# A change to a kernel

A Trainium2 kernel in raw Bass. Each change is traced through the code before it is run; then its result is given, and at the end why.

## The inputs

From the reference program:

~~~python
D_MODEL = 2048
BATCH = 1
SEQ = 512
DEPTH = 1
N_MEM = 256
N_MIXERS = 2
EXPAND = 2
INNER = EXPAND * D_MODEL
XA_HEADS = 4
XA_WIDTH = INNER // 4
XA_DIM = XA_WIDTH // XA_HEADS
MIX_WIDTH = INNER - XA_WIDTH
DN_HEAD_DIM = 128
DN_V_HEADS = MIX_WIDTH // DN_HEAD_DIM
DN_QK_HEADS = DN_V_HEADS // 2
DN_QK_WIDTH = DN_QK_HEADS * DN_HEAD_DIM
DN_CONV = 4
DN_CHUNK = 64
DN_MIX_COLS = 2 * DN_QK_WIDTH + MIX_WIDTH + 2 * DN_V_HEADS
DN_PROJ = DN_MIX_COLS + XA_WIDTH + INNER
SB_HEAD_DIM = 128
SB_HEADS = MIX_WIDTH // SB_HEAD_DIM
SB_BLOCK = 128
SB_MIX_COLS = 3 * MIX_WIDTH
SB_PROJ = SB_MIX_COLS + XA_WIDTH + INNER
EPS = 1e-6
PE_DIM = 256
MIX_WIDTH_2 = D_MODEL
ML_WIDTH = MIX_WIDTH_2 // 2
ML_HEADS = 4
ML_DV = ML_WIDTH // ML_HEADS
ML_DQK = ML_DV // 2
ML_QK = ML_HEADS * ML_DQK
ML_CONV = 4
ML_CHUNK = 64
HG_WIDTH = MIX_WIDTH_2 - ML_WIDTH
HG_EXPAND = 128
HG_HEADS = HG_WIDTH // HG_EXPAND
HG_DV = HG_WIDTH // HG_HEADS
HG_FDIM = HG_HEADS * HG_EXPAND
HG_CHUNK = 64
def setup_inputs(seed=0):
    out = dict(first_inputs(seed))
    for name, value in second_inputs(seed + 1).items():
        if name != "x":
            out[name + "_2"] = value
    return out
def setup_inputs(seed=0):
    import zlib
    import numpy as np
    out = dict(_drawn_inputs(seed))
    spreads = {}
    factors = {'norm_g': 3.185,
     'mem_norm_g': 8.0,
     'xa_q_norm_g': 8.0,
     'xa_k_norm_g': 8.0,
     'dn_out_norm_g': 20.991,
     'conv_b_2': 40.007,
     'ml_b_i_2': 64.0,
     'ml_norm_w_2': 49.296,
     'hg_norm_w_2': 28.896,
     'pe_norm_w_2': 200.0,
     'norm_w_2': 3.724,
     'hg_lb_2': 5.308,
     'p_2': 7.054,
     'w_pg_2': 8.0,
     'w_pe_2': 7.05}
    for name, (base, spread) in spreads.items():
        noise = np.random.default_rng([zlib.crc32(name.encode()), seed]).standard_normal(out[name].shape)
        drawn = base * np.exp(spread * noise) if base else spread * noise
        out[name] = __import__('jax').numpy.asarray(drawn.astype(out[name].dtype))
    for name, factor in factors.items():
        out[name] = (out[name] * factor).astype(out[name].dtype)
    return out
~~~

## The kernel

This version passes the check below. Parts that the changes do not touch are left out, as marked.

~~~python
from contextlib import ExitStack
import numpy as np
import concourse.bass as bass
from concourse import mybir
F32 = mybir.dt.float32
F32R = mybir.dt.float32r
U32 = mybir.dt.uint32
ALU = mybir.AluOpType
ACT = mybir.ActivationFunctionType
AX = mybir.AxisListType
P = 128
T = 512
D = 2048
KT = D // P
# ... lines 15 to 17 left out
QKH = 12
VH = 2 * QKH
XH = 4
# ... lines 21 to 26 stand in the diff
W_DN = W_XA + 4 * XH
W_OUT = W_DN + 6 * QKH
W_GATE = W_OUT + 2 * KT
W_ML = W_GATE + 1
W_HG = W_ML + 8 * MLH
W_OUT2 = W_HG + 4 * HGH
W_PE = W_OUT2 + KT
W_PG = W_PE + 2
W_END = W_PG + KT
# ... lines 36 to 44 left out
C_NORM2 = _cols(KT)
# ... lines 46 to 49 left out
C_PEN, C_FIN = _cols(KT), _cols(KT)
NPAR = _o[0]
class Steps:
    def __init__(self, eng, sem, pad):
        self.eng, self.sem, self.pad = eng, sem, pad
        self.start, self.loop, self.k, self.last = 0, 0, 0, None
    def did(self, ins, sem=None, value=None):
        if sem is None:
# ... lines 58 to 64 left out
    def settle(self):
        self.eng.sem_inc(self.pad, 1)
    def enter(self, i, per):
        self.start, self.k, self.per, self.last = self.start + self.k, 0, per, None
        self.loop = i * per
        if self.start > 0:
            self.last = (self.sem, self.start + self.loop)
    def leave(self, trips):
        assert self.k == self.per, ("steps in a trip", self.k)
        self.start, self.loop, self.k = self.start + trips * self.per, 0, 0
def tile_at(base, c, i=0, per=0):
    return (base + c) % 2, (base + c) // 2 + (per // 2) * i
def interleave(tiles, steps):
    parts = [("gemm", c, k) for c in range(tiles) for k in range(KT)]
    whole = sum(x[-1] for x in steps)
    order, done, due = [], 0, 0
    for n, part in enumerate(parts):
        while done < len(steps) and due * len(parts) <= n * whole:
            order.append(steps[done])
            due += steps[done][-1]
            done += 1
        order.append(part)
        if part[2] == KT - 1:
            order.append(("evict", part[1]))
    return order + steps[done:]
EARLY = 6
# ... lines 91 to 94 left out
ML_STEPS = [("ml_scores", 30), ("ml_sums", 30), ("ml_out", 40)]
# ... lines 96 to 100 left out
def build(nc, weights, xT, memT, peT, params, consts, out):
    ctx = ExitStack()
    def sb(name, shape, dt=F32):
        return ctx.enter_context(nc.sbuf_tensor(name, shape, dt))
    def sem(name):
        return ctx.enter_context(nc.semaphore(name))
    with ctx:
        w_raw = sb("w_raw", [P, 2, KT, P])
        w_hi = sb("w_hi", [P, 2, KT, P], F32R)
        w_lo = sb("w_lo", [P, 2, KT, P], F32R)
        a_hi = sb("a_hi", [P, KT, T], F32R)
        a_lo = sb("a_lo", [P, KT, T], F32R)
        par = sb("par", [P, NPAR])
        con = sb("con", [P, 4 + 2 * LEVELS, P])
        ones, ident, incl, reset = (con[:, n, :] for n in range(4))
# ... lines 116 to 122 stand in the diff
            return arena[:, start:start + n]
        def halves(start, n=T):
            return at(start, 2 * n).rearrange("p (a t) -> p a t", a=2)
        stage = at(0, 4 * T).rearrange("p (s t) -> p s t", s=4)
        sqr = halves(2048)
        root, rstd = at(3072), at(3584)
        BASE = 4096
# ... lines 130 to 164 left out
        xt = at(BASE, 8192).rearrange("p (k t) -> p k t", k=KT)
        ys = at(BASE + 8192, 8192).rearrange("p (k t) -> p k t", k=KT)
# ... lines 167 to 186 left out
        pe_src = at(20480, 1024).rearrange("p (k t) -> p k t", k=2)
        gemm_ps = [ctx.enter_context(nc.psum_tensor(f"gemm_ps{i}", [P, T], F32)) for i in range(2)]
# ... lines 189 to 191 left out
        y_dram = nc.dram_tensor("y_scratch", [2 * KT, P, T], F32)
        x2_dram = nc.dram_tensor("x2_scratch", [P, KT, T], F32)
# ... lines 194 to 200 stand in the diff
        gemm_done = [sem("gemm_done0"), sem("gemm_done1")]
        evicted = [sem("evicted0"), sem("evicted1")]
        names = ("src_loaded staged act_hi act_lo squared sq_summed root_ready rstd_ready "
# ... lines 204 to 207 left out
                 "t1 t1_sbuf dd lvl rk r_ready u u_sbuf o s_ready o_sq o_sum o_root dy_ready dy_stored gate gc_loaded "
                 "ys_loaded out_ready out_stored "
                 "g_x g_exp g_rowsT mcols_ready ml_stored h_lb h_lbexp x2_stored "
                 "m_conv m_silu m_gated m_gate ml_loaded mvT m_vn m_diff m_expd m_sc m_scd m_den m_num m_dencp m_hd m_sq "
# ... lines 212 to 218 stand in the diff
        def gains(c, n=1):
            return par[:, c:c + n]
# ... lines 221 to 226 left out
        def _(sp):
            for w in range(2):
                sp.dma_start(w_raw[:, w, :, :], weights[w]).then_inc(raw_loaded[w], 16)
            with sp.Fori(0, (W_END + 1) // 2 - 1) as i:
                for w in range(2):
                    sp.wait_ge(cut[w], i + 1)
                    sp.dma_start(w_raw[:, w, :, :], weights[bass.ds(2 * i + 2 + w, 1)].rearrange(
# ... lines 234 to 262 stand in the diff
                slot, n = tile_at(base, c, i, per)
                if k == 0:
                    pe.wait_ge(cut[slot], n + 1)
                    if not (isinstance(n, int) and n == 0):
                        pe.wait_ge(evicted[slot], n)
                if fill is not None:
                    pe.wait_ge(act_lo, CUT_AT[fill] + k + 1)
# ... lines 270 to 274 left out
                if k == KT - 1:
                    last.then_inc(gemm_done[slot], 1)
# ... lines 277 to 292 left out
            pe.wait_ge(evicted[1], W_AB // 2)
# ... lines 294 to 344 left out
            def dn_mix(step, j):
# ... lines 346 to 382 left out
                elif step[0] == "whole":
                    pe.wait_ge(s["t1_sbuf"], (LEVELS - 1) * j + step[1])
                    if step[1] == 1:
                        pe.wait_ge(s["kd_ready"], j + 1)
# ... lines 387 to 450 left out
            def run_sum(q):
                pe.wait_ge(s["sq_acc"], KT * (q - 1))
                pe.matmul(bankA[:, 0, :], ones, root, start=True, stop=True).then_inc(s["run_summed"], 1)
# ... lines 454 to 462 left out
            def ml_mix(step, j):
                if step[0] == "ml_scores":
                    for a in range(2):
                        slot, n = tile_at(W_ML, 6 + a, j, 8)
                        pe.wait_ge(evicted[slot], n + 1)
                    for a in range(2):
                        for n in range(NB):
                            last = pe.transpose(bankB[:, a, n * P:n * P + P], mv[:, a, n * P:n * P + P], ident)
                    last.then_inc(s["mvT"], 1)
                    pe.wait_ge(s["m_silu"], 2 * j + 2)
                    for n in range(NB):
                        o = (bankA, bankC)[n // 2][:, n % 2, n * P:T]
                        last = pe.matmul(o, mc[:, 1, n * P:n * P + P], mc[:, 0, n * P:T], start=True, stop=True)
                    last.then_inc(s["m_sc"], 1)
                elif step[0] == "ml_sums":
                    pe.wait_ge(s["m_scd"], j + 1)
                    pe.wait_ge(s["m_vn"], j + 1)
                    for n in range(NB):
                        last = pe.matmul(bankB[:, 0, n * P:T], ones, m_s[:, n, n * P:T], start=(n == 0),
                                         stop=(n == NB - 1))
                    last.then_inc(s["m_den"], 1)
                    for a in range(2):
                        for n in range(NB):
                            last = pe.matmul(bankC[:, a, n * P:T], m_vn[:, a, n, :], m_s[:, n, n * P:T],
                                             start=(n == 0), stop=(n == NB - 1))
                    last.then_inc(s["m_num"], 1)
                elif step[0] == "ml_out":
                    pe.wait_ge(s["m_sq"], j + 1)
                    for a in range(2):
                        last = pe.matmul(bankA[:, 0, :], ones, sqr[:, a, :], start=(a == 0), stop=(a == 1))
                    last.then_inc(s["m_sum"], 1)
# ... lines 494 to 567 left out
            for t in range(2):
                slot, n = tile_at(W_PE, t)
                pe.wait_ge(cut[slot], n + 1)
                for c in range(8):
                    e = 8 * t + c
                    if t == 0 and c < 2:
                        pe.wait_ge(act_lo, CUT_AT[6] + 2)
                        pe.wait_ge(evicted[c], used_before(W_PE, c))
                    else:
                        pe.wait_ge(s["e_out"], e - 1)
# ... lines 578 to 583 left out
                    if c < 7:
                        last.then_inc(s["e_done"], 1)
                    else:
                        last.then_inc(gemm_done[slot], 1)
            pe.wait_ge(s["h_yr"], HGH)
            run_sum(3)
            pe.wait_ge(s["e_out"], 16)
# ... lines 591 to 599 left out
        def _(v):
            d = Steps(v, dve_step, pad)
            def op(make, *args, sem=None, value=None):
                d.wait()
                d.did(make(*args), sem, value)
# ... lines 605 to 608 left out
            def scaled(dst, base, c, i=0, per=0, width=T, rows=P):
                slot, n = tile_at(base, c, i, per)
# ... lines 611 to 620 stand in the diff
                def product(k):
                    op(v.tensor_scalar, stage[:, k % 4, 0:width], src[:, k, :], gains(gain + k), None, ALU.mult,
                       sem=s["staged"], value=KT * GAINED[f] + k + 1)
                for k in range(blocks):
                    if gain is not None:
                        for kk in ((0, 1, 2) if k == 0 else (k + 2,)):
                            if kk < KT:
                                product(kk)
                    v.wait_ge(act_hi, CUT_AT[f] + k + 1)
# ... lines 630 to 644 stand in the diff
                for e in range(2):
                    op(v.scalar_tensor_tensor, kv[:, 2 * h + e, :], kv[:, 2 * h + e, :], gains(C_XK + e),
                       stage[:, h, 0:M], ALU.mult, ALU.mult, sem=s["kv_norm"] if e else None, value=h + 1)
            v.wait_ge(s["src_loaded"], 32)
# ... lines 649 to 656 left out
            op(v.tensor_scalar, ab[0:VH, 1, :], ab[0:VH, 1, :], 1.0, None, ALU.add, sem=s["ab_x"], value=3)
# ... lines 658 to 664 left out
            op(v.tensor_tensor, ab[0:VH, 1, :].rearrange("p (n t) -> p n t", n=NB),
               gc_rows[:, :, P - 1:P].to_broadcast([VH, NB, P]), gc_rows, ALU.subtract, sem=s["ab_x"], value=4)
# ... lines 667 to 670 left out
            v.wait_ge(s["colsT"], 1)
# ... lines 672 to 678 stand in the diff
                        scaled((xq, xz)[c // 2][:, c % 2, :], W_XA + 4 * h, c)
# ... lines 680 to 704 left out
            def dn_evict(c, g):
                if c < 2:
                    if not (isinstance(g, int) and g == 0):
                        v.wait_ge(s["gate"], 2 * g)
                    scaled(z_in[:, c, :], W_DN, c, g, 6)
                    return
                if c == 2:
                    v.wait_ge(evicted[1], 1)
# ... lines 713 to 715 left out
                    v.tensor_copy(cw, par[:, bass.ds(C_DNCONV + 16 * g, 16)] if not isinstance(g, int)
                                  else par[:, C_DNCONV + 16 * g:C_DNCONV + 16 * g + 16]).then_inc(dve_step, 1)
# ... lines 718 to 726 left out
            def dn_mix(step, j):
# ... lines 728 to 758 left out
                elif step[0] == "transposed":
# ... lines 760 to 771 left out
                    for a in range(2):
                        for n in range(NB):
                            op(v.tensor_scalar, kd[:, a, n, :], bankB[:, 0, n * P:n * P + P],
                               cb[:, n, 2, a:a + 1], None, ALU.mult,
                               sem=s["kd_ready"] if (a, n) == (1, NB - 1) else None, value=j + 1)
# ... lines 777 to 816 left out
                elif step[0] == "head_out":
                    v.wait_ge(s["gate"], 2 * j + 2)
# ... lines 819 to 825 left out
            def dn_trip(g, j, tiles=True, mix=True):
                for step in interleave(6 if tiles else 0, DN_STEPS if mix else []):
                    if step[0] == "evict":
# ... lines 829 to 834 stand in the diff
            with v.Fori(0, QKH - 1) as j:
                d.enter(j, DN_VECTOR_STEPS)
                dn_trip(j + 1, j)
            d.leave(QKH - 1)
            def add_tile(dst, base, c, i=0, per=0, q=None):
                slot, n = tile_at(base, c, i, per)
                v.wait_ge(gemm_done[slot], n + 1)
                op(v.tensor_tensor, dst, gemm_ps[slot][:, :], dst, ALU.add, sem=evicted[slot], value=n + 1)
                if q is not None:
                    add_squares(q, c if per == 0 else 2 * i + 2 + c, c)
            def add_squares(q, k, c):
                done = KT * (q - 2) + k + 1
                v.wait_ge(s["sq_run"], done)
                if isinstance(k, int) and k == 0:
                    op(v.tensor_copy, root, sqr[:, c, :], sem=s["sq_acc"], value=done)
                else:
                    op(v.tensor_tensor, root, root, sqr[:, c, :], ALU.add, sem=s["sq_acc"], value=done)
            for w in range(2):
                v.wait_ge(gemm_done[w], used_before(W_OUT, w))
            for step in interleave(EARLY, DN_STEPS):
                if step[0] == "gemm":
                    if step[1] == 0:
                        k = step[2]
# ... lines 858 to 863 stand in the diff
                        add_tile(xt[:, 0, :], W_OUT, 0)
                    if step[1] > 0:
                        add_tile(xt[:, step[1], :], W_OUT, step[1])
                else:
                    dn_mix(step, QKH - 1)
            v.wait_ge(s["src_loaded"], 48)
# ... lines 870 to 889 stand in the diff
            v.wait_ge(s["h_lbexp"], 1)
            op(v.tensor_scalar, h_tmp, h_tmp, 1.0, None, ALU.add)
            op(v.reciprocal, h_par[:, :, 0], h_tmp)
            op(v.tensor_scalar, h_par[:, :, 1], h_par[:, :, 0], -1.0, 1.0, ALU.mult, ALU.add)
# ... lines 894 to 900 left out
            op(v.tensor_scalar, f1, f1, 1.0, None, ALU.add, sem=s["g_x"], value=2)
# ... lines 902 to 913 left out
            op(v.tensor_tensor, ab[0:MLH, 2, :], ab[0:MLH, 3, :], ab[0:MLH, 4, :], ALU.add, sem=s["g_x"], value=3)
# ... lines 915 to 924 left out
            def ml_evict(c, g):
# ... lines 926 to 939 left out
                for t in range(1, 4):
                    op(v.scalar_tensor_tensor, o, m_raw[:, t:t + T], m_conv[:, tap + t:tap + t + 1], o,
                       ALU.mult, ALU.add, sem=s["m_conv"] if t == 3 else None, value=2 * g + c - 3)
            def ml_mix(step, j):
                if step[0] == "ml_scores":
# ... lines 945 to 953 left out
                    for n in range(NB):
                        op(v.tensor_scalar, m_s[:, n, n * P:T], m_rows[:, 0, n * P:T], m_cb[:, n:n + 1], 0.0,
                           ALU.add, ALU.min, sem=s["m_diff"], value=NB * j + n + 1)
# ... lines 957 to 982 left out
            def ml_trip(g, j, tiles=True, mix=True):
                for step in interleave(8 if tiles else 0, ML_STEPS if mix else []):
                    if step[0] == "evict":
# ... lines 986 to 991 stand in the diff
                       sem=s["m_gated"], value=g + 1)
                d.wait()
            ml_trip(0, None, mix=False)
            with v.Fori(0, MLH - 1) as j:
# ... lines 996 to 998 left out
            def hg_evict(c, g):
                first = isinstance(g, int) and g == 0
# ... lines 1001 to 1004 left out
                scaled((hg_in, hq_in, hf_in, hi_in)[c], W_HG, c, g, 4)
            v.wait_ge(s["m_gated"], MLH)
            for step in interleave(4, ML_STEPS):
                if step[0] == "evict":
# ... lines 1009 to 1014 stand in the diff
            blocks = "p (n t) -> p n t"
# ... lines 1016 to 1029 left out
            def hg_mix(step, j):
# ... lines 1031 to 1065 left out
                elif step[0] == "hg_state":
                    merge(LEVELS - 1, j)
                    b3 = h_b.rearrange(blocks, n=NB)
                    op(v.tensor_tensor, h_d.rearrange(blocks, n=NB), b3[:, :, P - 1:P].to_broadcast([P, NB, P]), b3,
                       ALU.subtract, sem=s["h_kx"], value=j + 1)
# ... lines 1071 to 1088 left out
            def hg_trip(g, j, tiles=True, mix=True):
                for step in interleave(4 if tiles else 0, HG_STEPS if mix else []):
                    if step[0] == "evict":
# ... lines 1092 to 1097 stand in the diff
            d.leave(HGH - 1)
            def low_part(f, k, src):
                v.wait_ge(act_hi, CUT_AT[f] + k + 1)
                op(v.tensor_tensor, a_lo[:, k, :], src, a_hi[:, k, :].bitcast(F32), ALU.subtract,
                   sem=act_lo, value=CUT_AT[f] + k + 1)
            for w in range(2):
                v.wait_ge(gemm_done[w], used_before(W_OUT2, w))
            for step in interleave(2, HG_STEPS):
# ... lines 1106 to 1114 stand in the diff
            v.wait_ge(s["src_loaded"], 64)
# ... lines 1116 to 1125 stand in the diff
                if e % 8 < 7:
                    v.wait_ge(s["e_done"], 7 * (e // 8) + e % 8 + 1)
# ... lines 1128 to 1136 stand in the diff
                k = c if per == 0 else 2 * i + 2 + c
# ... lines 1138 to 1156 stand in the diff
                   sem=s["out_ready"], value=k + 1)
        @block.scalar
        def _(act):
            d = Steps(act, act_step, pad)
            def op(dst, src, func, sem=None, value=None, **kw):
                d.wait()
                d.did(act.activation(dst, src, func, **kw), sem, value)
            def squares_and_high(q, f, src, width=T, gain=True, blocks=KT):
                if f is not None:
                    for w in range(2):
                        if used_before(FILLS[f], w):
                            act.wait_ge(gemm_done[w], used_before(FILLS[f], w))
# ... lines 1169 to 1178 left out
                if q is not None:
                    act.wait_ge(s["sq_summed"], KT * q + KT)
                    op(root[:, 0:width], bankA[:, 0, 0:width], ACT.Sqrt, s["root_ready"], q + 1,
                       bias=eps[:, :], scale=1.0 / D)
            act.dma_start(src_mem, memT).then_inc(s["src_loaded"], 16)
# ... lines 1184 to 1205 stand in the diff
                    act.wait_ge(s["kv_sum"], h - 1)
                op(sqr[:, h % 2, :], kv[:, 2 * h:2 * h + 2, :].rearrange("p c m -> p (c m)"), ACT.Square,
                   s["kv_sq"], h + 1)
            act.wait_ge(s["kv_sum"], XH)
            for h in range(XH):
                op(stage[:, h, 0:M], bankA[:, h // 2, h % 2 * M:h % 2 * M + M], ACT.Sqrt, s["kv_root"], h + 1,
                   bias=eps[:, :], scale=1.0 / (2 * P))
            act.wait_ge(s["vT_done"], 1)
            for b, bank in enumerate((bankB, bankC)):
# ... lines 1215 to 1220 stand in the diff
            op(ab[0:VH, 1, :], ab[0:VH, 1, :], ACT.Exp, s["ab_exp"], 1, scale=-1.0)
            op(ab[0:VH, 4, 0:1], par[0:VH, C_ALOG:C_ALOG + 1], ACT.Exp, s["ab_exp"], 2)
# ... lines 1223 to 1226 left out
            act.dma_start(gc_dram[:, :], ab[0:VH, 3, :]).then_inc(s["gc_stored"], 16)
            op(ab[0:VH, 1, :], ab[0:VH, 1, :], ACT.Exp, s["ab_exp"], 5)
# ... lines 1229 to 1234 stand in the diff
                        op(xz[:, step[1] - 2, :], xz[:, step[1] - 2, :], ACT.Silu, s["z_silu"], 2 * h + step[1] - 1)
                    elif step[0] == "q_norm":
                        slot, n = tile_at(W_XA + 4 * h, 1)
                        act.wait_ge(evicted[slot], n + 1)
# ... lines 1239 to 1256 left out
            def load_decay(j):
                rows = gc_dram[bass.ds(2 * j, 2), :] if not isinstance(j, int) else gc_dram[2 * j:2 * j + 2, :]
                act.dma_start(gcb[:, :, :], rows[None, :, :].to_broadcast([P, 2, T])).then_inc(s["gc_loaded"], 16)
            def gates(g):
                for c in range(2):
                    slot, n = tile_at(W_DN, c, g, 6)
                    act.wait_ge(evicted[slot], n + 1)
# ... lines 1264 to 1271 left out
            def dn_mix(step, j, g=None):
# ... lines 1273 to 1295 left out
                elif step[0] == "head_out":
# ... lines 1297 to 1305 left out
                    act.wait_ge(s["dy_ready"], 2 * j + 2)
                    y_rows = y_dram[bass.ds(2 * j, 2)] if not isinstance(j, int) else y_dram[2 * j:2 * j + 2]
# ... lines 1308 to 1313 stand in the diff
                    elif step[0] not in ("gemm", "evict"):
                        dn_mix(step, j, g)
                if not mix:
# ... lines 1317 to 1324 left out
            def load_early(k):
                act.dma_start(stage[:, k % 4:k % 4 + 2, :], y_dram[k:k + 2].rearrange("a p t -> p a t")).then_inc(
# ... lines 1327 to 1330 left out
            for w in range(2):
                act.wait_ge(gemm_done[w], used_before(W_OUT, w))
            for step in interleave(EARLY, DN_STEPS):
                if step[0] == "gemm":
                    if step[1] == 0:
                        k = step[2]
                        act.wait_ge(s[f"early_y{k // 2 % 2}"], 16 * (k // 4) + 16)
                        op(a_hi[:, k, :], stage[:, k % 4, :], ACT.Copy, act_hi, CUT_AT[2] + k + 1)
                        if k % 2 == 0 and 2 <= k < KT - 2:
# ... lines 1340 to 1346 stand in the diff
                        act.wait_ge(s["gate"], 2 * QKH)
                        act.dma_start(xt[:, 0:EARLY, :], xT[:, 0:EARLY, :]).then_inc(s["early_x"], 16)
            act.wait_ge(s["dy_stored"], 16 * QKH + 16)
# ... lines 1350 to 1355 stand in the diff
                if not isinstance(k, int) or KT * (q - 2) + k >= 2:
                    act.wait_ge(s["sq_acc"], KT * (q - 2) + k - 1)
                src = xt[:, k, :] if isinstance(k, int) else xt[:, bass.ds(k, 1), :].rearrange("p k t -> p (k t)")
# ... lines 1359 to 1373 stand in the diff
                act.wait_ge(s["run_summed"], q - 1)
                op(root, bankA[:, 0, :], ACT.Sqrt, s["root_ready"], q + 1, bias=eps[:, :], scale=1.0 / D)
            run_squares(2, W_OUT + KT)
            for w in range(2):
                act.wait_ge(evicted[w], used_before(W_GATE, w))
            act.dma_start(x2_dram[:, :, :], xt).then_inc(s["x2_stored"], 16)
            run_root(2)
# ... lines 1381 to 1386 stand in the diff
            act.wait_ge(s["g_x"], 2)
            op(f1, f1, ACT.Ln, s["g_exp"], 2)
# ... lines 1389 to 1395 left out
            def ml_mix(step, j):
                if step[0] == "ml_scores":
                    act.wait_ge(s["mvT"], j + 1)
                    op(m_vn[:, :, :, :], quad(bankB), ACT.Copy, s["m_vn"], j + 1)
                    for n in range(NB):
                        act.wait_ge(s["m_diff"], NB * j + n + 1)
                        op(m_s[:, n, n * P:T], m_s[:, n, n * P:T], ACT.Exp, s["m_expd"], NB * j + n + 1)
                elif step[0] == "ml_sums":
                    act.wait_ge(s["m_den"], j + 1)
                    op(m_den, bankB[:, 0, :], ACT.Copy, s["m_dencp"], j + 1)
                elif step[0] == "ml_out":
                    act.wait_ge(s["m_hd"], j + 1)
                    op(sqr[:, :, :], m_h[:, :, :], ACT.Square, s["m_sq"], j + 1)
                    act.wait_ge(s["m_sum"], j + 1)
                    op(m_den, bankA[:, 0, :], ACT.Sqrt, s["m_root"], j + 1, bias=eps[:, :], scale=1.0 / (2 * P))
                    act.wait_ge(s["m_yr"], j + 1)
                    y_rows = y2_dram[bass.ds(2 * j, 2)] if not isinstance(j, int) else y2_dram[2 * j:2 * j + 2]
# ... lines 1413 to 1418 stand in the diff
                    elif step[0] not in ("gemm", "evict"):
                        ml_mix(step, j)
                if tiles:
                    for c in range(4):
                        slot, n = tile_at(W_ML, c, g, 8)
                        act.wait_ge(evicted[slot], n + 1)
# ... lines 1425 to 1427 left out
                    act.dma_start(m_rows[:, :, :], rows[None, :, :].to_broadcast([P, 2, T])).then_inc(
# ... lines 1429 to 1431 left out
            ml_trip(0, None, mix=False)
            with act.Fori(0, MLH - 1) as j:
# ... lines 1434 to 1441 stand in the diff
                    slot, n = tile_at(W_HG, 2, j, 4)
                    act.wait_ge(evicted[slot], n + 1)
                    op(h_eb, hf_in, ACT.Sigmoid, s["h_sig"], 2 * j + 1)
# ... lines 1445 to 1460 left out
                elif step[0] == "hg_out":
# ... lines 1462 to 1466 left out
                    y_row = y2_dram[bass.ds(j + 2 * MLH, 1)] if not isinstance(j, int) else y2_dram[2 * MLH + j:2 * MLH + j + 1]
# ... lines 1468 to 1474 stand in the diff
                    act.wait_ge(evicted[slot], n + 1)
                    op(h_gate, hg_in, ACT.Silu, s["h_gs"], g + 1)
                if mix:
# ... lines 1478 to 1483 left out
            def load_y2(k):
                n = min(2, KT - 1 - k)
                act.dma_start(stage[:, k % 4:k % 4 + n, :], y2_dram[k:k + n].rearrange("a p t -> p a t")).then_inc(
# ... lines 1487 to 1489 left out
            for w in range(2):
                act.wait_ge(gemm_done[w], used_before(W_OUT2, w))
# ... lines 1492 to 1504 left out
            act.dma_start(xt[:, 0:4, :], x2_dram[:, 0:4, :]).then_inc(s["x2_loaded"], 16)
# ... lines 1506 to 1534 stand in the diff
                act.dma_start(out[:, k:k + 4, :], xt[:, k:k + 4, :]).then_inc(s["out_stored"], 16)
            act.wait_ge(s["out_stored"], 16 * (KT // 4))
XA_ORDER = ([("gemm", c, k) if k < KT else ("evict", c) for c in range(2) for k in range(KT + 1)]
# ... lines 1538 to 1541 left out
def kernel(**inputs):
# ... lines 1543 to 1554 left out
    qk, mix = QKH * P, VH * P
# ... lines 1556 to 1624 left out
~~~

## The check

Each version is built for the chip and then run in the instruction-level simulator with its race detector on. The run must end, and the outputs must be finite and agree with the reference within bounds. A version can fail by a data race, a semaphore race, a deadlock, NaN or inf, wrong values, a read of memory that it has not written, or a refusal by the build. The simulator fills memory that was never written with NaN and refuses most reads of bytes that still belong to an earlier tile. The race detector takes semaphore waits and drains, with what follows from them, as order. Queue order serves between TensorE's matmuls and transposes, except in the row-tile case below; on another engine it does not order a compute instruction's write after an earlier compute instruction's read, whatever the distance. It also counts as data races, when nothing orders them, two engines on one PSUM bank and 32-partition quadrant, reads included; two matmuls from different row tiles of one tiling mode into one bank and quadrant; and two Pool instructions in which different Q7 cores both read or both write the same 16 partitions, the cores being counted from each operand's start partition. A wait on an engine's compute instruction covers its earlier compute instructions. Most reads of SBUF or PSUM bytes last written under another tensor's name are refused, padding included.

## Change 1, to the kernel above

~~~diff
--- before.py
+++ after.py
@@ -21,6 +21,7 @@
 MLH = 4
 HGH = 8
 LEVELS = 7
+LOW_AT = 4
 W_MEM = 0
 W_AB = 2 * (XH * 256) // P
 W_XA = W_AB + 1
@@ -116,7 +117,6 @@
         low = con[:, 4:4 + LEVELS, :].bitcast(U32)
         lowT = con[:, 4 + LEVELS:4 + 2 * LEVELS, :].bitcast(U32)
         eps = sb("eps", [P, 1])
-        nul = sb("nul", [P, 1])
         arena = sb("arena", [P, 21504])
         def at(start, n=T):
             assert start + n <= 21504
@@ -194,7 +194,7 @@
         y2_dram = nc.dram_tensor("y2_scratch", [KT, P, T], F32)
         ml_dram = nc.dram_tensor("ml_scratch", [MLH, 2, T], F32)
         gc_dram = nc.dram_tensor("gc_scratch", [VH, T], F32)
-        dve_step, act_step, pool_step, pad = sem("dve_step"), sem("act_step"), sem("pool_step"), sem("pad")
+        dve_step, act_step, pad = sem("dve_step"), sem("act_step"), sem("pad")
         const_loaded, filled = sem("const_loaded"), sem("filled")
         raw_loaded = [sem("raw_loaded0"), sem("raw_loaded1")]
         cut = [sem("cut0"), sem("cut1")]
@@ -212,7 +212,7 @@
                  "m_sum m_root m_yr m_yst "
                  "h_cut h_sig h_fb h_ln h_vT h_vns h_qk h_diag h_dr h_ex h_wr h_pr h_pred h_ebx h_kx h_kxe h_kdr h_kT "
                  "h_kds h_st h_sr h_o h_osq h_osum h_ort h_yr h_yst h_gs "
-                 "e_done e_out sg_out sq_run sq_acc run_summed x_new kd_ready mem_hi0 mem_hi1 early_y0 early_y1 early_x x2_loaded").split()
+                 "e_done e_out sg_out sq_run sq_acc run_summed x_new kd_ready w_hi0 w_hi1 pe_loaded early_y0 early_y1 early_x x2_loaded").split()
         s = {n: sem(n) for n in names}
         act_hi, act_lo = s["act_hi"], s["act_lo"]
         block = ctx.enter_context(nc.Block())
@@ -234,29 +234,6 @@
                         "a p k c -> p (a k) c")).then_inc(raw_loaded[w], 16)
             for w in range(2):
                 sp.wait_ge(raw_loaded[w], 16 * ((W_END + 1) // 2))
-        @block.gpsimd
-        def _(pool):
-            def low_tile(w, n):
-                pool.wait_ge(s[f"mem_hi{w}"], n + 1)
-                pool.tensor_tensor(w_lo[:, w, :, :], w_raw[:, w, :, :], w_hi[:, w, :, :].bitcast(F32),
-                                   ALU.subtract).then_inc(cut[w], 1)
-            def cut_tile(w, n, i):
-                pool.wait_ge(raw_loaded[w], 16 * n + 16)
-                if True:
-                    pool.wait_ge(gemm_done[w], n)
-                pool.tensor_tensor(w_hi[:, w, :, :].rearrange("p k c -> p (k c)"),
-                                   w_raw[:, w, :, :].rearrange("p k c -> p (k c)"),
-                                   nul[:, 0:1].to_broadcast([P, KT * P]), ALU.add).then_inc(pool_step, 1)
-                pool.wait_ge(pool_step, 2 * i + w + 1)
-                pool.tensor_tensor(w_lo[:, w, :, :], w_raw[:, w, :, :], w_hi[:, w, :, :].bitcast(F32),
-                                   ALU.subtract).then_inc(cut[w], 1)
-            pool.wait_ge(filled, 2)
-            with pool.Fori(0, W_AB // 2) as i:
-                for w in range(2):
-                    low_tile(w, i)
-            with pool.Fori(0, (W_END - W_AB) // 2) as i:
-                for w in range(2):
-                    cut_tile(w, i + W_AB // 2, i)
         @block.tensor
         def _(pe):
             def gemm(base, c, k, fill=None, i=0, per=0, width=T):
@@ -611,10 +588,15 @@
                 v.wait_ge(gemm_done[slot], n + 1)
                 op(v.tensor_tensor, dst, gemm_ps[slot][0:rows, 0:width], rstd[0:rows, 0:width], ALU.mult,
                    sem=evicted[slot], value=n + 1)
+            def cut_low(base, c, i=0, per=0):
+                slot, n = tile_at(base, c, i, per)
+                v.wait_ge(s[f"w_hi{slot}"], n + 1)
+                op(v.tensor_tensor, w_lo[:, slot, :, :], w_raw[:, slot, :, :], w_hi[:, slot, :, :].bitcast(F32),
+                   ALU.subtract, sem=cut[slot], value=n + 1)
             def reciprocal_root(q, width=T):
                 v.wait_ge(s["root_ready"], q + 1)
                 op(v.reciprocal, rstd[:, 0:width], root[:, 0:width], sem=s["rstd_ready"], value=q + 1)
-            def fill(f, src, gain, width=T, blocks=KT):
+            def fill(f, src, gain, width=T, blocks=KT, ahead=None):
                 for w in range(2):
                     if used_before(FILLS[f], w):
                         v.wait_ge(gemm_done[w], used_before(FILLS[f], w))
@@ -630,15 +612,19 @@
                     op(v.tensor_tensor, a_lo[:, k, 0:width],
                        stage[:, k % 4, 0:width] if gain is not None else src[:, k, :],
                        a_hi[:, k, 0:width].bitcast(F32), ALU.subtract, sem=act_lo, value=CUT_AT[f] + k + 1)
+                    if k == blocks // 2 and ahead is not None:
+                        cut_low(ahead, 0)
             op(v.memset, eps[:, :], EPS, sem=filled, value=1)
-            op(v.memset, nul[:, :], 0.0, sem=filled, value=2)
             op(v.memset, ab[:, 3, :], 0.0)
             v.wait_ge(const_loaded, 48)
+            cut_low(W_MEM, 0)
+            cut_low(W_MEM, 1)
             v.wait_ge(s["src_loaded"], 16)
             fill(0, src_mem, C_MEMN, M)
             reciprocal_root(0, M)
             for c in range(W_AB):
                 scaled(kv[:, c, :], W_MEM, c, width=M)
+                cut_low(W_MEM, c + 2)
             for h in range(XH):
                 v.wait_ge(s["kv_root"], h + 1)
                 op(v.reciprocal, stage[:, h, 0:M], stage[:, h, 0:M])
@@ -672,7 +658,9 @@
             op(v.tensor_copy, at(20992), bankB[:, 0, :], sem=s["cols_ready"], value=1)
             for h in range(XH):
                 for step in XA_ORDER:
-                    if step[0] == "evict":
+                    if step[0] == "gemm" and step[2] == LOW_AT:
+                        cut_low(W_XA + 4 * h, step[1] + 1)
+                    elif step[0] == "evict":
                         c = step[1]
                         if c >= 2 and h > 0:
                             v.wait_ge(s["y_ready"], 2 * h)
@@ -829,6 +817,8 @@
                         dn_evict(step[1], g)
                     elif step[0] != "gemm":
                         dn_mix(step, j)
+                    elif step[2] == LOW_AT:
+                        cut_low(W_DN, step[1] + 1, g, 6)
             op(v.memset, raw[:, 0:3], 0.0)
             v.sem_inc(s["dy_stored"], 16)
             dn_trip(0, None, mix=False)
@@ -858,6 +848,8 @@
                         v.wait_ge(act_hi, CUT_AT[2] + k + 1)
                         op(v.tensor_tensor, a_lo[:, k, :], stage[:, k % 4, :], a_hi[:, k, :].bitcast(F32),
                            ALU.subtract, sem=act_lo, value=CUT_AT[2] + k + 1)
+                    if step[2] == LOW_AT:
+                        cut_low(W_OUT, step[1] + 1)
                 elif step[0] == "evict":
                     if step[1] == 1:
                         v.wait_ge(s["early_x"], 16)
@@ -870,20 +862,23 @@
             with v.Fori(0, (KT - EARLY) // 2) as i:
                 d.enter(i, 0)
                 for c in range(2):
+                    cut_low(W_OUT + EARLY, c + 1, i, 2)
                     add_tile(xt[:, bass.ds(2 * i + EARLY + c, 1), :].rearrange("p k t -> p (k t)"),
                              W_OUT + EARLY, c, i, 2)
             d.leave((KT - EARLY) // 2)
             v.wait_ge(s["ys_loaded"], 16)
-            fill(3, ys, None)
-            for c in range(2):
-                add_tile(xt[:, c, :], W_OUT + KT, c, q=2)
+            fill(3, ys, None, ahead=W_OUT + KT + 1)
+            add_tile(xt[:, 0, :], W_OUT + KT, 0, q=2)
+            cut_low(W_OUT + KT, 2)
+            add_tile(xt[:, 1, :], W_OUT + KT, 1, q=2)
             with v.Fori(0, KT // 2 - 1) as i:
                 d.enter(i, 0)
                 for c in range(2):
+                    cut_low(W_OUT + KT + 2, c + 1, i, 2)
                     add_tile(xt[:, bass.ds(2 * i + 2 + c, 1), :].rearrange("p k t -> p (k t)"),
                              W_OUT + KT + 2, c, i, 2, 2)
             d.leave(KT // 2 - 1)
-            fill(4, xt, C_NORM2)
+            fill(4, xt, C_NORM2, ahead=W_GATE + 1)
             reciprocal_root(2)
             op(v.tensor_tensor, h_tmp, par[:, C_HGL + HGH:C_HGL + 2 * HGH], par[:, C_HGL:C_HGL + HGH], ALU.subtract,
                sem=s["h_lb"], value=1)
@@ -986,6 +981,8 @@
                         ml_evict(step[1], g)
                     elif step[0] != "gemm":
                         ml_mix(step, j)
+                    elif step[2] == LOW_AT:
+                        cut_low(W_ML, step[1] + 1, g, 8)
                 if tiles:
                     v.wait_ge(s["m_gate"], g + 1)
                     op(v.tensor_tensor, m_g[:, :, :], m_o[:, :, :], m_z[:, :, :], ALU.mult,
@@ -1009,6 +1006,8 @@
                     hg_evict(step[1], 0)
                 elif step[0] != "gemm":
                     ml_mix(step, MLH - 1)
+                elif step[2] == LOW_AT:
+                    cut_low(W_HG, step[1] + 1)
             v.wait_ge(s["m_yst"], 16 * MLH)
             def by_pair(x, l):
                 return x.rearrange("p (b t) -> p b t", t=2 << l)
@@ -1092,6 +1091,8 @@
                         hg_evict(step[1], g)
                     elif step[0] != "gemm":
                         hg_mix(step, j)
+                    elif step[2] == LOW_AT:
+                        cut_low(W_HG, step[1] + 1, g, 4)
             with v.Fori(0, HGH - 1) as j:
                 d.enter(j, HG_VECTOR_STEPS)
                 hg_trip(j + 1, j)
@@ -1106,9 +1107,12 @@
                 if step[0] == "gemm":
                     if step[1] == 0 and step[2] < KT - 1:
                         low_part(5, step[2], stage[:, step[2] % 4, :])
+                    if step[1] == 0 and step[2] == LOW_AT:
+                        cut_low(W_OUT2, 1)
                 elif step[0] != "evict":
                     hg_mix(step, HGH - 1)
             low_part(5, KT - 1, h_y)
+            cut_low(W_OUT2, 2)
             v.wait_ge(s["x2_loaded"], 16)
             for c in range(2):
                 add_tile(xt[:, c, :], W_OUT2, c, q=3)
@@ -1116,10 +1120,11 @@
             with v.Fori(0, KT // 2 - 1) as i:
                 d.enter(i, 0)
                 for c in range(2):
+                    cut_low(W_OUT2 + 2, c + 1, i, 2)
                     add_tile(xt[:, bass.ds(2 * i + 2 + c, 1), :].rearrange("p k t -> p (k t)"),
                              W_OUT2 + 2, c, i, 2, 3)
             d.leave(KT // 2 - 1)
-            v.wait_ge(s["src_loaded"], 80)
+            v.wait_ge(s["pe_loaded"], 16)
             fill(6, pe_src, None, blocks=2)
             for e in range(16):
                 slot, n = tile_at(W_PE, e // 8)
@@ -1128,9 +1133,11 @@
                 else:
                     v.wait_ge(gemm_done[slot], n + 1)
                 op(v.tensor_copy, ets[:, e, :], gemm_ps[e % 2][:, :], sem=s["e_out"], value=e + 1)
+                if e in (2, 10):
+                    cut_low(W_PE, e // 8 + 1)
             for w in range(2):
                 v.sem_inc(evicted[w], 1)
-            fill(7, xt, C_PEN)
+            fill(7, xt, C_PEN, ahead=W_PG + 1)
             reciprocal_root(3)
             def gated(c, base, i=0, per=0):
                 slot, n = tile_at(base, c, i, per)
@@ -1138,19 +1145,24 @@
                 x_, e_ = ((xt[:, k, :], ets[:, k, :]) if isinstance(k, int) else
                           (a[:, bass.ds(k, 1), :].rearrange("p k t -> p (k t)") for a in (xt, ets)))
                 v.wait_ge(gemm_done[slot], n + 1)
-                op(v.tensor_tensor, stage[:, c, :], gemm_ps[slot][:, :], rstd, ALU.mult, sem=evicted[slot],
+                op(v.tensor_tensor, stage[:, c % 2, :], gemm_ps[slot][:, :], rstd, ALU.mult, sem=evicted[slot],
                    value=n + 1)
                 v.wait_ge(s["sg_out"], k + 1)
-                op(v.tensor_tensor, stage[:, c, :], stage[:, c, :], e_, ALU.mult)
-                op(v.tensor_tensor, x_, x_, stage[:, c, :], ALU.add, sem=s["x_new"], value=k + 1)
-                add_squares(4, k, c)
-            for c in range(2):
-                gated(c, W_PG)
-            with v.Fori(0, KT // 2 - 1) as i:
+                op(v.tensor_tensor, stage[:, c % 2, :], stage[:, c % 2, :], e_, ALU.mult)
+                op(v.tensor_tensor, x_, x_, stage[:, c % 2, :], ALU.add, sem=s["x_new"], value=k + 1)
+                add_squares(4, k, c % 2)
+            gated(0, W_PG)
+            cut_low(W_PG, 2)
+            gated(1, W_PG)
+            with v.Fori(0, KT // 2 - 2) as i:
                 d.enter(i, 2)
                 for c in range(2):
+                    cut_low(W_PG + 2, c + 1, i, 2)
                     gated(c, W_PG + 2, i, 2)
-            d.leave(KT // 2 - 1)
+            d.leave(KT // 2 - 2)
+            cut_low(W_PG, KT - 1)
+            for c in range(2):
+                gated(KT - 2 + c, W_PG)
             reciprocal_root(4)
             for k in range(KT):
                 op(v.scalar_tensor_tensor, xt[:, k, :], xt[:, k, :], gains(C_FIN + k), rstd, ALU.mult, ALU.mult,
@@ -1184,22 +1196,22 @@
             act.dma_start(par[:, :], params).then_inc(const_loaded, 16)
             act.dma_start(con[:, 0:4, :], consts[:, 0:4, :]).then_inc(const_loaded, 16)
             act.dma_start(con[:, 4:4 + 2 * LEVELS, :], consts[:, 4:4 + 2 * LEVELS, :]).then_inc(const_loaded, 16)
-            def high_tile(t):
-                w, n = tile_at(W_MEM, t)
-                act.wait_ge(raw_loaded[w], 16 * n + 16)
-                if n > 0:
-                    act.wait_ge(gemm_done[w], n)
-                op(w_hi[:, w, :, :], w_raw[:, w, :, :], ACT.Copy, s[f"mem_hi{w}"], n + 1)
-            act.wait_ge(filled, 2)
+            def cut_high(base, c, i=0, per=0):
+                slot, n = tile_at(base, c, i, per)
+                act.wait_ge(raw_loaded[slot], 16 * n + 16)
+                if not (isinstance(n, int) and n == 0):
+                    act.wait_ge(gemm_done[slot], n)
+                op(w_hi[:, slot, :, :], w_raw[:, slot, :, :], ACT.Copy, s[f"w_hi{slot}"], n + 1)
+            act.wait_ge(filled, 1)
             for t in range(2):
-                high_tile(t)
+                cut_high(W_MEM, t)
             act.wait_ge(s["src_loaded"], 16)
             squares_and_high(0, 0, src_mem, M)
-            for t in range(2, W_AB):
-                high_tile(t)
             act.wait_ge(s["squared"], KT)
             act.wait_ge(s["staged"], KT)
             act.dma_start(src0, xT).then_inc(s["src_loaded"], 16)
+            for t in range(2, W_AB + 2):
+                cut_high(W_MEM, t)
             for h in range(XH):
                 act.wait_ge(evicted[1], h + 1)
                 if h >= 2:
@@ -1215,6 +1227,7 @@
                 op(vmem[:, :, b * T:b * T + T], bank[:, :, :], ACT.Copy, s["v_done"], b + 1)
             act.wait_ge(s["src_loaded"], 32)
             squares_and_high(1, 1, src0)
+            cut_high(W_AB, 2)
             act.wait_ge(s["ab_x"], 1)
             op(ab[32:32 + VH, 2, :], ab[32:32 + VH, 0, :], ACT.Sigmoid)
             act.wait_ge(s["ab_x"], 2)
@@ -1229,6 +1242,8 @@
             act.wait_ge(s["gc_stored"], 16)
             for h in range(XH):
                 for step in XA_ORDER:
+                    if step[0] == "evict":
+                        cut_high(W_XA + 4 * h, step[1] + 2)
                     if step[0] == "evict" and step[1] >= 2:
                         slot, n = tile_at(W_XA + 4 * h, step[1])
                         act.wait_ge(evicted[slot], n + 1)
@@ -1308,6 +1323,8 @@
                     act.dma_start(y_rows.rearrange("a p t -> p a t"), yo[:, :, :]).then_inc(s["dy_stored"], 16)
             def dn_trip(g, j, mix=True):
                 for step in interleave(6, DN_STEPS if mix else []):
+                    if step[0] == "evict":
+                        cut_high(W_DN, step[1] + 2, g, 6)
                     if step[0] == "evict" and step[1] >= 2:
                         act.wait_ge(s["conv"], 4 * g + step[1] - 1)
                         op(cv[:, step[1] - 2, :], cv[:, step[1] - 2, :], ACT.Silu, s["silu"], 4 * g + step[1] - 1)
@@ -1340,7 +1357,9 @@
                             act.wait_ge(act_hi, CUT_AT[2] + k)
                             act.wait_ge(act_lo, CUT_AT[2] + k)
                             load_early(k + 2)
-                elif step[0] != "evict":
+                elif step[0] == "evict":
+                    cut_high(W_OUT, step[1] + 2)
+                else:
                     dn_mix(step, QKH - 1)
                     if step[0] == "natural":
                         act.wait_ge(s["dq_norm"], 2 * QKH)
@@ -1350,6 +1369,11 @@
             act.dma_start(xt[:, EARLY:KT, :], xT[:, EARLY:KT, :]).then_inc(s["src_loaded"], 16)
             act.wait_ge(s["y_stored"], 16 * XH)
             act.dma_start(ys, y_dram[KT:2 * KT].rearrange("a p t -> p a t")).then_inc(s["ys_loaded"], 16)
+            with act.Fori(0, (KT - EARLY) // 2) as i:
+                d.enter(i, 0)
+                for c in range(2):
+                    cut_high(W_OUT + EARLY, c + 2, i, 2)
+            d.leave((KT - EARLY) // 2)
             act.wait_ge(s["ys_loaded"], 16)
             squares_and_high(None, 3, ys, gain=False)
             def run_square(q, k, c):
@@ -1359,15 +1383,18 @@
                 d.wait()
                 d.settle()
                 d.did(act.activation(sqr[:, c, :], src, ACT.Square), s["sq_run"], KT * (q - 2) + k + 1)
-            def run_squares(q, base):
+            def run_squares(q, base, first=True):
                 def one(k, c, slot, n):
                     act.wait_ge(evicted[slot], n + 1)
                     run_square(q, k, c)
                 for c in range(2):
+                    if first:
+                        cut_high(base, c + 2)
                     one(c, c, *tile_at(base, c))
                 with act.Fori(0, KT // 2 - 1) as i:
                     d.enter(i, 0)
                     for c in range(2):
+                        cut_high(base + 2, c + 2, i, 2)
                         one(2 * i + 2 + c, c, *tile_at(base + 2, c, i, 2))
                 d.leave(KT // 2 - 1)
             def run_root(q):
@@ -1381,6 +1408,7 @@
             squares_and_high(None, 4, xt)
             act.wait_ge(s["h_lb"], 1)
             op(h_tmp, h_tmp, ACT.Exp, s["h_lbexp"], 1)
+            cut_high(W_GATE, 2)
             f1 = ab[32:32 + MLH, 1, :]
             act.wait_ge(s["g_x"], 1)
             op(f1, f1, ACT.Exp, s["g_exp"], 1, scale=-1.0)
@@ -1413,6 +1441,8 @@
                     act.dma_start(y_rows.rearrange("a p t -> p a t"), m_y[:, :, :]).then_inc(s["m_yst"], 16)
             def ml_trip(g, j, tiles=True, mix=True):
                 for step in interleave(8 if tiles else 0, ML_STEPS if mix else []):
+                    if step[0] == "evict":
+                        cut_high(W_ML, step[1] + 2, g, 8)
                     if step[0] == "evict" and step[1] in (4, 5):
                         act.wait_ge(s["m_conv"], 2 * g + step[1] - 3)
                         op(mc[:, step[1] - 4, :], mc[:, step[1] - 4, :], ACT.Silu, s["m_silu"], 2 * g + step[1] - 3)
@@ -1434,8 +1464,11 @@
                 d.enter(j, 1)
                 ml_trip(j + 1, j)
             d.leave(MLH - 1)
-            for step in ML_STEPS:
-                ml_mix(step, MLH - 1)
+            for step in interleave(4, ML_STEPS):
+                if step[0] == "evict":
+                    cut_high(W_HG, step[1] + 2)
+                elif step[0] != "gemm":
+                    ml_mix(step, MLH - 1)
             act.wait_ge(s["m_yst"], 16 * MLH)
             def hg_mix(step, j):
                 if step[0] == "hg_prep":
@@ -1468,7 +1501,10 @@
                     act.dma_start(y_row.rearrange("a p t -> p (a t)"), h_y).then_inc(s["h_yst"], 16)
             def hg_trip(g, j, tiles=True, mix=True):
                 for step in interleave(4 if tiles else 0, HG_STEPS if mix else []):
-                    if step[0] not in ("gemm", "evict"):
+                    if step[0] == "evict":
+                        if mix:
+                            cut_high(W_HG, step[1] + 2, g, 4)
+                    elif step[0] != "gemm":
                         hg_mix(step, j)
                 if tiles:
                     slot, n = tile_at(W_HG, 0, g, 4)
@@ -1506,29 +1542,36 @@
             op(a_hi[:, KT - 1, :], h_y, ACT.Copy, act_hi, CUT_AT[5] + KT)
             act.wait_ge(act_hi, CUT_AT[5] + KT)
             act.wait_ge(act_lo, CUT_AT[5] + KT)
+            for c in range(2):
+                cut_high(W_OUT2, c + 2)
             act.wait_ge(s["h_yst"], 16 * HGH)
             act.dma_start(xt[:, 4:KT, :], x2_dram[:, 4:KT, :]).then_inc(s["src_loaded"], 16)
-            act.wait_ge(s["src_loaded"], 64)
-            act.dma_start(pe_src, peT).then_inc(s["src_loaded"], 16)
-            run_squares(3, W_OUT2)
-            act.wait_ge(s["src_loaded"], 80)
+            act.dma_start(pe_src, peT).then_inc(s["pe_loaded"], 16)
+            run_squares(3, W_OUT2, first=False)
+            act.wait_ge(s["pe_loaded"], 16)
             squares_and_high(None, 6, pe_src, gain=False, blocks=2)
+            for c in range(2):
+                cut_high(W_PE, c + 2)
             run_root(3)
             squares_and_high(None, 7, xt)
             def gate(c, base, i=0, per=0):
                 slot, n = tile_at(base, c, i, per)
                 k = c if per == 0 else 2 * i + 2 + c
                 act.wait_ge(evicted[slot], n + 1)
-                op(stage[:, c, :], stage[:, c, :], ACT.Sigmoid, s["sg_out"], k + 1)
+                op(stage[:, c % 2, :], stage[:, c % 2, :], ACT.Sigmoid, s["sg_out"], k + 1)
                 act.wait_ge(s["x_new"], k + 1)
-                run_square(4, k, c)
+                run_square(4, k, c % 2)
             for c in range(2):
+                cut_high(W_PG, c + 2)
                 gate(c, W_PG)
-            with act.Fori(0, KT // 2 - 1) as i:
+            with act.Fori(0, KT // 2 - 2) as i:
                 d.enter(i, 0)
                 for c in range(2):
+                    cut_high(W_PG + 2, c + 2, i, 2)
                     gate(c, W_PG + 2, i, 2)
-            d.leave(KT // 2 - 1)
+            d.leave(KT // 2 - 2)
+            for c in range(2):
+                gate(KT - 2 + c, W_PG)
             run_root(4)
             for k in range(0, KT, 4):
                 act.wait_ge(s["out_ready"], k + 4)
~~~

### Trace

1. Hunks in order.
- `LOW_AT = 4` is added.
- Tensor `nul` goes.
- `pool_step` goes.
- Names `mem_hi0/1` become `w_hi0/1`, and `pe_loaded` is new.
- The whole gpsimd block, which wrote `w_hi`/`w_lo` and incremented `cut`, goes.
- Vector: `cut_low` writes `w_lo` and increments `cut[slot]`. `fill` gains `ahead`. `filled` now reaches 1. Calls of `cut_low` appear in the MEM, XA, DN, OUT, GATE, ML, HG, OUT2, PE and PG phases. The `pe_src` wait moves to `pe_loaded`. The `gated` loop drops to 6 trips plus a tail.
- Scalar: `cut_high` writes `w_hi` and increments `w_hi{slot}` in the same phases. The `src0` DMA moves earlier. There is a new loop over W_OUT+EARLY, `run_squares(first=)`, and an interleaved last ML head. The gate loop has 6 trips plus a tail.

2. Bases: W_AB 16, W_XA 17, W_DN 33, W_OUT 105, W_GATE 137, W_ML 138, W_HG 170, W_OUT2 202, W_PE 218, W_PG 220, W_END 236. Each tile 0..235 must be cut once and in order, because the semaphores count.

3. Vector coverage:
- MEM: 0, 1, then `c + 2` for c 0..15 gives 2..17.
- XA: `W_XA + 4*h, c+1` gives 18..21 up to 30..33.
- DN, per 6: g=0 34..39, g=11 100..105.
- EARLY: 106..111. Loop base 111, `c+1`, 5 trips: 112,113 up to 120,121.
- `fill(3, ahead=122)` gives 122, then 123. Loop base 123, 7 trips: 124,125 up to 136,137.
- `fill(4, ahead=138)`.
- ML: g=0 139..146, g=3 163..170.
- HG g=0: 171..174. g=1 175..178, g=7 199..202.
- 203, 204. Loop base 204: 205,206 up to 217,218.
- e=2: 219. e=10: 220. `fill(7)`: 221. Then 222. Loop base 222, 6 trips: 223,224 up to 233,234. Then `KT - 1` gives 235.
There is no gap and no repeat.

4. Scalar coverage:
- 0, 1, then 2..17, then `W_AB, 2` = 18. XA `c+2`: 19..34. DN: 35..106. EARLY: 107..112. Loop base 111, `c+2`: 113..122.
- `run_squares(2)`: 123,124, loop 125..138. `W_GATE, 2` = 139. ML: 140..171. Last ML head: 172..175.
- HG trips with mix: g=1 176..179, g=7 200..203. Trip 0 has no mix and cuts nothing, which matches 172..175 being made by the ML block.
- OUT2: 204,205. Loop with base+2=204: 206..219. PE: 220,221. PG: 222,223. Loop 6 trips: 224..235.
This is complete as well.

5. Buffers. Can `w_hi` be overwritten while it is read? `cut_high` of tile t waits `gemm_done[slot] >= n`, meaning tile t-2 has finished. PE began t-2 only after `cut[slot] >= n`, which follows the vector's read of the old `w_hi`. `w_lo` is rewritten after `w_hi{slot} >= n+1`, which carries the same gemm completion. `w_raw` is reloaded after `cut[w]`, which follows the vector read directly and the scalar read through `w_hi`. Each `raw_loaded` semaphore has one DMA in flight. Closed.

6. Could the early MEM phase stall? Scalar cuts 0,1, then does squares and highs, then the `src0` DMA, then 2..17. Tile 17 waits gemm 15. Vector evicts 15 and then wants tile 17. PE needs cut 15, made after vector's eviction of 13. Scalar's kv squares start later and nothing before gemm 15 needs them. Tile 18 needs gemm 16, which runs from fill 1, and scalar has done its highs by then. It closes.

7. The moved `src0` DMA waits `squared >= KT` and `staged >= KT`, so both readers of `src_mem` are done. `a_lo` takes `stage`, not `src`. `kv` tiles were already written beside this DMA before the change, and `kv` is still used after `src0` lands. `src_loaded` 16 was passed by vector before `staged`, so that increment cannot feed the earlier wait.

8. Does the interleaved order stay free of cycles? In `interleave`, tile c has gemm k=0..15 then evict c. Scalar at evict c needs PE's gemm c. PE's gemm c needs `cut` of c, made by vector at tile c-1, k=4. That needs scalar's high of c, made at evict c-2. Each of these dependencies points backwards in the shared list. The first tile of a trip relies on evict 5 (DN), 7 (ML) or 3 (HG) of the previous one; for example 39 is cut high at g=0 evict 4 and wanted at gemm 5 k=4. Mixer steps precede or follow in the same list on all engines.

9. One irregular place is the W_OUT early block. Tile 105 is evicted only at evict 1, after `early_x`, which scalar issues at its "natural" step. Scalar's new evict 2 waits gemm 107, which needs that eviction. If "natural" came after evict 2, this would be a cycle. The DN_STEPS list is left out. The old code already had vector at evict 1 and PE at gemm 2 held by this DMA, and scalar's issue waits `dq_norm >= 24`, which vector must have supplied before evict 1. That places the work behind "natural" early, though its exact position is not printed. It stays a small residue.

10. OUT loop, first trip: vector wants 112 (scalar made it at evict 5, gemm 110 done), adds 111, wants 113 (scalar i=0, gemm 111). Last trip: 120, add 119, 121, add 120. Scalar's 122 waits gemm 120. Scalar then makes the highs of fill 3, and vector's `ahead` 122 is ready. No cycle.

11. `run_squares(2)`: scalar makes 123 (gemm 121), squares tile 0, makes 124 (gemm 122), squares tile 1. Vector adds 121, waits `sq_run`, cuts 123, adds 122. PE's 122 needs cut 122, not cut 123. In the loop, scalar's 125 waits gemm 123, whose cut came before. i=6: 137 needs gemm 135, 138 needs gemm 136. Good.

12. OUT2: cut 203 occurs at gemm 0 k=4, its high made in g=7. 204 and 205 wait gemm 202 and 203 only. PE phase: 219's high comes from the last `run_squares` trip, and vector cuts it at e=2 before PE wants it at e=8. 220 waits `gemm_done[0] >= 110` (e=7 done); vector asks at e=10. 221 waits gemm 219, whose e copies do not need it. Then `fill(7)` takes 221.

13. PG: vector gated(0) waits `sg_out 1`, and scalar first makes 222, needing gemm 220 only. Loop k runs 2..13, the tail k=14,15. `tile_at(220,14)` = slot 0, n 117, and the loop's last tile 233 precedes it. `c % 2` keeps stage and sqr indices at 0,1. `x_new`, `sq_run` and `sq_acc` continue by k.

14. Step counts: ops with `sem` take no step, shown by `d.enter(i, 0)` around `add_tile`. The new cuts all have `sem`, so per-trip constants hold; `gated` still has one plain op each, 2 per trip. After `leave`, `last` keeps an expression of i, as it did after the old add loops and `run_squares`; the internals of `wait` are left out. Inside a trip the first op is now often a cut, whose buffers are ordered by step 5; the next op waits on it and so covers the older ones.

15. `pe_src`: the DMA no longer waits for `src_loaded` 64, but has its own semaphore, so neither count is ambiguous. It still follows `h_yst` 128, after all HG work. `xt[4:]` is guarded by vector's `src_loaded` 64. `filled` 1 covers `eps`; `nul` has no printed reader left.

16. Legality: `cut_low` has the shapes the Pool form had, in SBUF, both inputs starting at partition 0, so the cross-quadrant hazard the Trainium skill describes in "VectorE: DVE Perf Modes" does not arise. The scalar Copy to `w_hi` is the form already used for MEM tiles. Hi plus lo still rebuilds the weight.

17. The riskiest new access is scalar's overwrite of `w_hi` inside the interleaved trips, closed by `act.wait_ge(gemm_done[slot], n)` with counts contiguous over 0..235. The only open point is the position in step 9. The forecast is a pass.

Verdict before the run: it passes the check (chance of passing: 84 in 100).

### Result

The version passed the check. It also gave the right result on a Trainium2 chip.

## Why change 1 passed

A near version deadlocked:

~~~text
DeadlockException: Deadlock detected!
simulate(): machine quiescent with 40 timeline(s) still parked — deadlock:
  core 0 I-10646: parked on SemWait { wait: SyncWait { sync_type: semaphore, id: 244, ant_name: Some("run_summed"), wait_mode: sem_ge_imm, wait_value: Some(2), wait_reg: None }, receive_overhead_ns: 4 }
  core 0 I-10844: parked on SemWait { wait: SyncWait { sync_type: semaphore, id: 96, ant_name: Some("barrier_Pool_Activation_PE_DVE_SP_gather"), wait_mode: sem_ge_imm, wait_value: Some(4), wait_reg: None }, receive_overhead_ns: 8 }
[cut]
~~~

From that version to this one:

~~~diff
--- before.py
+++ after.py
@@ -1551,7 +1551,7 @@
             act.wait_ge(s["pe_loaded"], 16)
             squares_and_high(None, 6, pe_src, gain=False, blocks=2)
-            run_root(3)
             for c in range(2):
                 cut_high(W_PE, c + 2)
+            run_root(3)
             squares_and_high(None, 7, xt)
             def gate(c, base, i=0, per=0):
~~~

The tightest place is the PE-embedding phase, where `cut_high(W_PE, c + 2)` now stands before `run_root(3)`. Vector, after copying e = 10, runs `if e in (2, 10): cut_low(W_PE, e // 8 + 1)`. That is tile 220, which waits for `w_hi0` at 111. Scalar's `cut_high(W_PE, 2)` supplies it and needs, beside its loaded weights, only `gemm_done[0]` at 110, which tile 218 gives at e = 7. Its second cut, tile 221, waits for tile 219, finished at e = 15. By then vector has been released, so no circle forms.

In the near version `run_root(3)` came first and waited for `run_summed` at 2, exactly the parked wait in the message. TensorE issues `run_sum(3)` only after both tiles of the e loop. Vector stays at the cut of tile 220 with `e_out` at 11. TensorE passes e = 12, which wants 11, and stops at e = 13, which wants 12. `run_summed` stays at 1, and scalar never makes the high part of tile 220. The printed part of the message shows this wait and one at a barrier, and the rest is cut; the vector and TensorE ends follow from the code. The deciding rule comes from the code: each engine runs its waits in program order, and these three wait in a circle.

The trace in hindsight. The forecast was right. Step 12 came closest: it placed tile 220 at `gemm_done[0] >= 110` and vector's demand at e = 10. It never set either against `run_root(3)`, and step 17 named another place as riskiest.

Step 8 is false in "The first tile of a trip relies on evict 5 (DN), 7 (ML) or 3 (HG)". The high parts of the first tiles come from evicts 4, 6 and 2, for example 39 = 33 + 4 + 2; the later evicts make the second tiles.

Step 9 rested on the left-out DN_STEPS, step 14 on the left-out `wait`, and step 7 on unprinted addresses of `kv` and `src0`. The pass removes the doubts about a deadlock at `early_x` and about the step counts.

To carry over. When per-tile preparation moves from an engine of its own into the streams of engines that also wait on each other, check at each new cut that no earlier wait of its producer depends on work that the cut's consumer still has to release.
